# First feed-forward stage: hi and lo operand halves fused into one 512-column matmul over a full PSUM bank, with the combination tiles reworked

A Trainium2 kernel in Tile, reviewed for correctness before it was run.

## The reference

~~~python
import jax
import jax.numpy as jnp
from jax import lax
import numpy as np
D_MODEL = 2048
BATCH = 1
SEQ = 512
DEPTH = 1
CHUNK = 64
Q_BLOCK = 128
MIX_WIDTH = D_MODEL
HG_WIDTH = MIX_WIDTH // 2
SB_WIDTH = MIX_WIDTH - HG_WIDTH
HG_HEAD_DIM = 128
HG_HEADS = HG_WIDTH // HG_HEAD_DIM
SB_HEAD_DIM = 128
SB_HEADS = SB_WIDTH // SB_HEAD_DIM
D_FF = -(-(8 * D_MODEL) // (3 * 256)) * 256
IN_COLS = 4 * HG_WIDTH + 3 * SB_WIDTH
IN_SPLITS = (HG_WIDTH, 2 * HG_WIDTH, 3 * HG_WIDTH, 4 * HG_WIDTH,
             4 * HG_WIDTH + SB_WIDTH, 4 * HG_WIDTH + 2 * SB_WIDTH)
N_MOD = 6
EPS = 1e-6
TINY = 1e-30
kernel_name = "hymba_hgrn2_stickbreaking_adaln_trunk"
def rms_norm(x, g):
    xf = x.astype(jnp.float32)
    y = xf * lax.rsqrt(jnp.mean(xf * xf, axis=-1, keepdims=True) + EPS)
    return (y * g.astype(jnp.float32)).astype(x.dtype)
def hgrn2_mixer(q, f_logit, v, g, lb, out_g):
    bsz, seq, _ = q.shape
    n_chunks = seq // CHUNK
    f32 = jnp.float32
    lb = lb.astype(f32)
    fl = f_logit.astype(f32)
    q_act = jax.nn.silu(q.astype(f32))
    forget = lb + (1.0 - lb) * jax.nn.sigmoid(fl)
    log_f = jnp.log(jnp.maximum(forget, TINY))
    key = (1.0 - lb) * jax.nn.sigmoid(-fl)
    def to_chunks(t):
        return t.reshape(bsz, n_chunks, CHUNK, HG_HEADS, HG_HEAD_DIM).transpose(1, 0, 3, 2, 4)
    causal = jnp.tril(jnp.ones((CHUNK, CHUNK), dtype=bool))[:, :, None]
    def chunk_step(state, inp):
        q_c, k_c, v_c, lf_c = inp
        b = jnp.cumsum(lf_c, axis=2)
        diff = b[:, :, :, None, :] - b[:, :, None, :, :]
        decay = jnp.where(causal, jnp.exp(jnp.where(causal, diff, 0.0)), 0.0)
        scores = jnp.einsum('bhtd,bhsd,bhtsd->bhts', q_c, k_c, decay)
        o_intra = jnp.einsum('bhts,bhsv->bhtv', scores, v_c)
        o_inter = jnp.einsum('bhtd,bhdv->bhtv', q_c * jnp.exp(b), state)
        b_last = b[:, :, -1, :]
        k_to_end = k_c * jnp.exp(b_last[:, :, None, :] - b)
        state = jnp.exp(b_last)[..., None] * state + jnp.einsum('bhsd,bhsv->bhdv', k_to_end, v_c)
        return state, o_intra + o_inter
    state0 = jnp.zeros((bsz, HG_HEADS, HG_HEAD_DIM, HG_HEAD_DIM), f32)
    _, o = lax.scan(chunk_step, state0,
                    (to_chunks(q_act), to_chunks(key), to_chunks(v.astype(f32)), to_chunks(log_f)))
    o = o.transpose(1, 0, 3, 2, 4).reshape(bsz, seq, HG_HEADS, HG_HEAD_DIM)
    o = rms_norm(o, out_g.reshape(HG_HEADS, HG_HEAD_DIM))
    return o.reshape(bsz, seq, HG_WIDTH) * jax.nn.silu(g.astype(f32))
def stick_breaking_mixer(q, k, v, q_g, k_g, out_g):
    bsz, seq, _ = q.shape
    f32 = jnp.float32
    def heads(t):
        return t.astype(f32).reshape(bsz, seq, SB_HEADS, SB_HEAD_DIM).transpose(0, 2, 1, 3)
    qh = rms_norm(heads(q), q_g)
    kh = rms_norm(heads(k), k_g)
    vh = heads(v)
    key_pos = jnp.arange(seq)
    scale = SB_HEAD_DIM ** -0.5
    def query_block(blk):
        q0 = blk * Q_BLOCK
        qb = lax.dynamic_slice_in_dim(qh, q0, Q_BLOCK, axis=2)
        z = jnp.einsum('bhqd,bhkd->bhqk', qb, kh) * scale
        q_pos = q0 + jnp.arange(Q_BLOCK)
        earlier = key_pos[None, :] < q_pos[:, None]
        log_keep = jnp.where(earlier, jax.nn.log_sigmoid(-z), 0.0)
        log_keep_between = lax.cumsum(log_keep, axis=3, reverse=True) - log_keep
        a = jnp.where(earlier, jnp.exp(jax.nn.log_sigmoid(z) + log_keep_between), 0.0)
        return jnp.einsum('bhqk,bhkv->bhqv', a, vh)
    o = lax.map(query_block, jnp.arange(seq // Q_BLOCK))
    o = o.transpose(1, 0, 3, 2, 4).reshape(bsz, seq, SB_HEADS, SB_HEAD_DIM)
    o = rms_norm(o, out_g.reshape(SB_HEADS, SB_HEAD_DIM))
    return o.reshape(bsz, seq, SB_WIDTH)
def setup_inputs(seed: int = 0) -> dict:
    key = jax.random.key(seed)
    ks = jax.random.split(key, 16)
    f32 = jnp.float32
    def normal(k, shape, scale):
        return jax.random.normal(k, shape, f32) * scale
    def gain(k, shape):
        return 1.0 + 0.02 * jax.random.normal(k, shape, f32)
    return {
        'x': normal(ks[0], (BATCH, SEQ, D_MODEL), 1.0),
        'c': normal(ks[1], (BATCH, D_MODEL), 1.0),
        'norm1_g': gain(ks[2], (DEPTH, D_MODEL)),
        'w_in': normal(ks[3], (DEPTH, D_MODEL, IN_COLS), D_MODEL ** -0.5),
        'hg_lb_logits': normal(ks[4], (DEPTH, HG_WIDTH), 0.5),
        'hg_out_g': gain(ks[5], (DEPTH, HG_WIDTH)),
        'sb_q_g': gain(ks[6], (DEPTH, SB_HEAD_DIM)),
        'sb_k_g': gain(ks[7], (DEPTH, SB_HEAD_DIM)),
        'sb_out_g': gain(ks[8], (DEPTH, SB_WIDTH)),
        'w_out': normal(ks[9], (DEPTH, MIX_WIDTH, D_MODEL), MIX_WIDTH ** -0.5),
        'norm2_g': gain(ks[10], (DEPTH, D_MODEL)),
        'w_ffn_in': normal(ks[11], (DEPTH, D_MODEL, 2 * D_FF), D_MODEL ** -0.5),
        'w_ffn_out': normal(ks[12], (DEPTH, D_FF, D_MODEL), D_FF ** -0.5),
        'w_ada': normal(ks[13], (DEPTH, D_MODEL, N_MOD * D_MODEL), 0.5 * D_MODEL ** -0.5),
        'b_ada': normal(ks[14], (DEPTH, N_MOD * D_MODEL), 0.01),
    }
def reference(x, c, norm1_g, w_in, hg_lb_logits, hg_out_g, sb_q_g, sb_k_g, sb_out_g,
              w_out, norm2_g, w_ffn_in, w_ffn_out, w_ada, b_ada):
    lb_soft = jax.nn.softmax(hg_lb_logits.astype(jnp.float32), axis=0)
    lower_bounds = jnp.cumsum(lb_soft, axis=0) - lb_soft[0]
    cond = jax.nn.silu(c)
    for layer in range(DEPTH):
        mod = cond @ w_ada[layer] + b_ada[layer]
        sh1, sc1, g1, sh2, sc2, g2 = [m[:, None, :] for m in jnp.split(mod, N_MOD, axis=-1)]
        h = rms_norm(x, norm1_g[layer]) * (1.0 + sc1) + sh1
        proj = h @ w_in[layer]
        hg_q, hg_f, hg_i, hg_g, sb_q, sb_k, sb_v = jnp.split(proj, IN_SPLITS, axis=-1)
        o_hg = hgrn2_mixer(hg_q, hg_f, hg_i, hg_g, lower_bounds[layer], hg_out_g[layer])
        o_sb = stick_breaking_mixer(sb_q, sb_k, sb_v, sb_q_g[layer], sb_k_g[layer], sb_out_g[layer])
        mixed = jnp.concatenate([o_hg, o_sb], axis=-1).astype(x.dtype) @ w_out[layer]
        x = x + g1 * mixed
        h = rms_norm(x, norm2_g[layer]) * (1.0 + sc2) + sh2
        gate, up = jnp.split(h @ w_ffn_in[layer], 2, axis=-1)
        x = x + g2 * ((jax.nn.silu(gate) * up) @ w_ffn_out[layer])
    return x
_drawn_inputs = setup_inputs
def setup_inputs(seed=0):
    import zlib
    import numpy as np
    out = dict(_drawn_inputs(seed))
    spreads = {}
    factors = {'norm1_g': 8.0,
     'hg_out_g': 8.0,
     'sb_q_g': 8.0,
     'sb_k_g': 8.0,
     'sb_out_g': 8.0,
     'norm2_g': 8.0,
     'b_ada': 4.489}
    for name, (base, spread) in spreads.items():
        noise = np.random.default_rng([zlib.crc32(name.encode()), seed]).standard_normal(out[name].shape)
        drawn = base * np.exp(spread * noise) if base else spread * noise
        out[name] = jnp.asarray(drawn.astype(out[name].dtype))
    for name, factor in factors.items():
        out[name] = (out[name] * factor).astype(out[name].dtype)
    return out
~~~

## The kernel before

This version passed the check below.

Parts that the change does not touch are left out, as marked.

~~~python
from contextlib import ExitStack
from functools import partial
import numpy as np
import concourse.bass as bass
import concourse.tile as tile
from concourse import mybir
from concourse._compat import with_exitstack
F32 = mybir.dt.float32
F32R = mybir.dt.float32r
U8 = mybir.dt.uint8
BF16 = mybir.dt.bfloat16
AF = mybir.ActivationFunctionType
ALU = mybir.AluOpType
P = 128
D = 2048
KT = 16
T = 512
NH = 8
FF = 5632
FM = 44
HT = 256
HALF = 8
CHUNKS = (3, 3, 4, 4, 4, 4)
ORDER = (2, 1, 7, 6, 4, 5, 3)
AHEAD = 300
SC2_EARLY = 8
HG_TASKS = 8
EARLY = 3
Y = {"norm": 7.0, "qk": 5.0, "z": 4.0, "aA": 10.0, "oA": 2.0, "aB": 4.5, "oB": 2.5,
     "base": 6.5, "level": 2.2, "r1": 3.0, "r2": 2.4, "ho": 1.8,
     "settle": 20.0, "shrow": 6.0, "fix": 2.6, "hgtask": 30.0, "task": 5.0}
EPS = 1e-6
TINY = 1e-30
LN_TINY_CAP = 44.0
NEG = -1e30
POS_OF_TRUE = [0, 2, 1, 3]
TRUE_OF_POS = [0, 2, 1, 3]
C_BADA, C_N1, C_N2, C_LB, C_HGO, C_SBO, C_QG, C_KG = 0, 96, 112, 128, 136, 144, 152, 153
N_SMALL = 154
# ... lines 40 to 98 left out
def trunk(ctx, tc, a):
    nc = tc.nc
    V, S, G = nc.vector, nc.scalar, nc.gpsimd
    clock = Clock()
    PE = Timed(nc.tensor, clock)
    const = ctx.enter_context(tc.tile_pool(name="const", bufs=1))
    wp = ctx.enter_context(tc.tile_pool(name="wp", bufs=3))
    xctx = ctx.enter_context(ExitStack())
    xop = xctx.enter_context(tc.tile_pool(name="xop", bufs=1, side="right"))
    hp = ctx.enter_context(tc.tile_pool(name="hp", bufs=1))
    dram = ctx.enter_context(tc.tile_pool(name="dram", bufs=1, space=bass.MemoryType.DRAM))
    psum = ctx.enter_context(tc.tile_pool(name="psum", bufs=4, space=bass.MemoryType.PSUM))
    def acc(name):
        return psum.tile([P, T], F32, tag="acc", name=name)
    def att(name):
        return psum.tile([P, T], F32, tag="att", name=name, bufs=2)
    def att2(name):
        return psum.tile([P, 2 * T], F32, tag="att2", name=name, bufs=1)
    cond = const.tile([P, D], F32, name="cond")
    small = const.tile([P, N_SMALL], F32, name="small")
    ones = const.tile([P, P], F32, name="ones")
    G.memset(ones, 1.0)
    one = ones[:, 0:1]
    epsb = const.tile([P, 1], F32, name="epsb")
    G.memset(epsb, EPS)
    lead = const.tile([P, 2], F32, name="lead")
    left = [KT] * 6
    mod = const.tile([P, 96], F32, name="mod")
    gain1 = const.tile([P, KT], F32, name="gain1")
    gain2 = const.tile([P, KT], F32, name="gain2")
    rcol = const.tile([P, 4], F32, name="rcol")
    ident2 = const.tile([P, P], F32, name="ident2")
    def small_col(base, i=0):
        return small[:, base + i:base + i + 1]
    def raw_tile(shape, name):
        return wp.tile(shape, F32, tag="raw", name=name, bufs=4)
    def row_load(src, name):
        w = raw_tile([P, D], name)
        nc.sync.dma_start(w, src)
# ... lines 138 to 157 left out
    def mcol(comp, k):
        assert comp == SC1 or not left[comp]
        return mod[:, comp * KT + k:comp * KT + k + 1]
    def load(src, shape, name):
        r = raw_tile(shape, name + "r")
        nc.sync.dma_start(r, src)
        return r
    spare, count = [], [0]
    def split(r, shape, name):
# ... lines 167 to 169 left out
        else:
            hi = wp.tile(shape, F32R, tag="hi", name=name + "h")
            lo = wp.tile(shape, F32R, tag="lo", name=name + "l")
# ... lines 173 to 175 left out
        return hi, lo
    def weights(src, shape, name):
        return split(load(src, shape, name), shape, name)
    def three(out, whi, wlo, xhi, xlo, start, stop):
        PE.matmul(out, whi, xhi, start=start, stop=False)
        PE.matmul(out, whi, xlo, start=False, stop=False)
# ... lines 182 to 186 left out
    def rstd_small(pool, ss, n, name):
        av = pool.tile([P, n], F32, tag=f"av{n}", name=f"av{name}")
        y = pool.tile([P, n], F32, tag=f"y{n}", name=f"y{name}")
        tmp = pool.tile([P, n], F32, tag=f"tm{n}", name=f"tm{name}")
# ... lines 191 to 195 left out
    def rstd_wide(pool, ss, ps, name, tags, bufs, y):
        PE.matmul(ps, ones, ss, start=True, stop=True)
        av, tmp = (pool.tile([P, T], F32, tag=tag, name=f"w{i}{name}", bufs=bufs) for i, tag in enumerate(tags))
# ... lines 199 to 202 left out
    hhi = hp.tile([P, KT, T], F32R, tag="hhi", name="hhi")
    hlo = hp.tile([P, KT, T], F32R, tag="hlo", name="hlo")
    xo = xop.tile([P, KT, T], F32, tag="xo", name="xo")
    vctx = ctx.enter_context(ExitStack())
    vp = vctx.enter_context(tc.tile_pool(name="vp", bufs=1))
    cst = vp.tile([P, 5, P], F32, name="cst")
    msk = vp.tile([P, 7, 2, P], U8, name="msk")
    ident = cst[:, 0]
    vh = vp.tile([P, 4, 1024], F32, name="vh")
    scr = vp.tile([P, 4, T], F32, name="scr")
    sbx = ExitStack()
    sb = sbx.enter_context(tc.tile_pool(name="sb", bufs=2))
    ss1 = sb.tile([P, 4, P], F32, tag="orow", name="ss1", bufs=1).rearrange("p a b -> p (a b)")
# ... lines 216 to 230 left out
    for k in range(KT):
        xk = xo[:, k]
        if k == 0:
# ... lines 234 to 239 left out
            whi = wp.tile([P, 1024], F32R, tag="hi", name="wi0h")
            wlo = wp.tile([P, 1024], F32R, tag="lo", name="wi0l")
# ... lines 242 to 257 left out
        else:
            sq = sb.tile([P, T], F32, tag="qT" if k % 2 else "kT", name=f"sq{k}", bufs=1)
# ... lines 260 to 278 left out
    def sb_project(h):
# ... lines 280 to 298 left out
        else:
            rows = sb.tile([P, 4, 384], F32, tag="rows", name=f"rows{h}")
# ... lines 301 to 306 left out
    qkg = const.tile([P, 2], F32, name="qkg")
    def row_norm_scale(o_ps, name, pool, tp=None):
        ss = pool.tile([P, 4], F32, tag="oss", name=f"oss{name}")
        orow = pool.tile([P, 4, P], F32, tag="orow" if pool is sb else "rc", name=f"orow{name}", bufs=1)
# ... lines 311 to 320 left out
    seg = sb.tile([P, 1280], BF16, name="seg", bufs=1)
# ... lines 322 to 325 left out
    def sb_prepare(h):
# ... lines 327 to 330 left out
        ss = sb.tile([P, 8], F32, tag="ss", name=f"ss{h}")
        junk = sb.tile([P, P], F32, tag="colm", name=f"junk{h}", bufs=2)
# ... lines 333 to 338 left out
    def sb_attend(h):
# ... lines 340 to 344 left out
        qT = sb.tile([P, 4, P], F32, tag="qT", name=f"qT{h}", bufs=1)
        kT = sb.tile([P, 4, P], F32, tag="kT", name=f"kT{h}", bufs=1)
# ... lines 347 to 351 left out
        L = sb.tile([P, 1280], F32, tag="L", name=f"L{h}", bufs=1)
        I = sb.tile([P, 1280], F32, tag="I", name=f"I{h}", bufs=1)
# ... lines 354 to 388 left out
        for grp, (tiles, offs, width, Lg, Ig) in enumerate(groups):
# ... lines 390 to 392 left out
            for i, off in zip(tiles, offs):
                for b in range(i + 1):
                    src = Lg if b % 2 else Ig
                    PE.transpose(tp[:, nb * P:nb * P + P], src[:, off + b * P:off + b * P + P], ident)
                    nb += 1
            aT = Lg
            S.copy(aT, tp[:, 0:width])
            yield Y["oB"] if grp else Y["oA"]
            if grp == 0:
                o_ps = att(f"sbo{h}")
            nb = 0
            for i in tiles:
# ... lines 405 to 411 left out
    def sb_tail(h, o_ps):
        while h and h - 1 not in done:
            yield 0.5
        tp = yield from row_norm_scale(o_ps, f"sb{h}", sb)
        S.activation(xo[:, 8 + h], tp, AF.Identity, scale=small_col(C_SBO, h))
        done.add(h)
    def tasks_every(gap, items):
# ... lines 419 to 423 left out
    rb = sb.tile([P, T], F32, tag="I", name="rb1", bufs=1)
    def first_norm():
        ps = att("ssum")
        rstd_wide(sb, ss1, ps, "n1", ("qT", "L"), 1, rb)
        for k in range(KT):
            V.tensor_mul(xo[:, k], xo[:, k], rb)
        yield 6.0
        tp = att("rcolT")
        for t in range(4):
            PE.transpose(tp[:, t * P:t * P + P], rb[:, t * P:t * P + P], ident)
        for t in range(4):
            V.tensor_copy(rcol[:, t:t + 1], tp[:, t * P:t * P + 1])
    clock.start(tasks_every(3.7, [partial(ada, SH1, k) for k in range(KT)]))
    clock.start(first_norm())
    sb_project(0)
    sb_project(1)
    for k in range(KT):
        xk = xo[:, k]
        S.activation(xk, xk, AF.Identity, scale=gain1[:, k:k + 1], bias=mcol(SH1, k))
        S.copy(hhi[:, k], xk)
        V.tensor_sub(hlo[:, k], xk, hhi[:, k].bitcast(F32))
    V.tensor_scalar(qkg[:, 0:1], small_col(C_QG), P ** -0.5, None, op0=ALU.mult)
    V.tensor_copy(qkg[:, 1:2], small_col(C_KG))
    shrow = xo[:, 0:4].rearrange("p a b -> p (a b)")
    ba = const.tile([P, 14], F32, name="ba")
    def spread(dst, cols, n0, n1):
        n = n1 - n0
        tp = att(f"spread{n1}")
        PE.transpose(tp[0:n, 0:P], cols[:, n0:n1], ident)
        row = sb.tile([P, P], F32, tag="colm", name=f"row{n1}_{n}", bufs=2)
        S.copy(row[0:n], tp[0:n, 0:P])
        d = dram.tile([n, P], F32, name=f"drow{n1}_{n}")
        nc.sync.dma_start(d, row[0:n])
        nc.sync.dma_start(dst[:, 0:n * P], bass.AP(tensor=d.tensor, offset=d.offset, ap=[[0, P], [1, n * P]]))
    def fix(j):
        gemv(row_load(a["w_fix"][j], f"fix{j}"), shrow, ba[:, j:j + 1])
    def settle(n0, n1, slot, dst, h=None):
        brow = xo[:, slot]
        yield Y["settle"]
        spread(brow, ba, n0, n1)
        for t in range(4):
            V.scalar_tensor_tensor(dst[:, t], dst[:, t], rcol[:, t:t + 1], brow[:, 0:(n1 - n0) * P],
                                   op0=ALU.mult, op1=ALU.add)
        if h is not None:
# ... lines 468 to 502 left out
    lbt = const.tile([P, NH], F32, name="lbt")
    oml = const.tile([P, NH], F32, name="oml")
# ... lines 505 to 507 left out
    lbs = const.tile([P, NH], F32, name="lbs")
# ... lines 509 to 511 left out
    V.tensor_scalar(oml, lbt, -1.0, 1.0, op0=ALU.mult, op1=ALU.add)
    def mtile(src, name, xhi, xlo, out, nk=KT):
        n = 0
        raw = load(src, [P, nk, P], name)
        for c0 in range(0, nk, HALF):
            w = min(HALF, nk - c0)
            whi, wlo = split(raw[:, c0:c0 + w], [P, w, P], f"{name}_{c0}")
            for kk in range(w):
                three(out, whi[:, kk], wlo[:, kk], xhi[:, c0 + kk], xlo[:, c0 + kk], n == 0, n == nk - 1)
                n += 1
                clock.run()
    def silu_into(dst, src, s):
        S.activation(s, src, AF.Abs)
        S.activation(s, s, AF.Exp, scale=-1.0)
        S.activation(s, s, AF.Ln, bias=one)
        V.scalar_tensor_tensor(s, src, 0.0, s, op0=ALU.min, op1=ALU.subtract)
        S.activation(s, s, AF.Exp)
        V.tensor_mul(dst, src, s)
    def hg_project(h, R, KEY, Q):
        f = acc(f"hgf{h}")
        mtile(a["w_hg"][h, 0], f"whf{h}", hhi, hlo, f)
        T1, LS = scr[:, 0], scr[:, 1]
# ... lines 534 to 546 left out
        V.tensor_sub(R, R, LS)
        q = acc(f"hgq{h}")
        mtile(a["w_hg"][h, 1], f"whq{h}", hhi, hlo, q)
        silu_into(Q, q, scr[:, 2])
    def hg_gate(h, SG):
        g = acc(f"hgg{h}")
        mtile(a["w_hg"][h, 2], f"whg{h}", hhi, hlo, g)
        silu_into(SG, g, scr[:, 0])
    def hg_attend(h, lf, K, Q):
        Pf = lf
        Sf = hg.tile([P, T], F32, tag="Sf", name=f"Sf_{h}")
        dgs = hg.tile([P, 4, P], F32, tag="dgs", name=f"dgs{h}")
# ... lines 559 to 561 left out
        def half(tname, m, n):
            return hg.tile([P, 2, T // 4 // m, m], F32, tag=tname, name=f"{tname}{h}_{n}", bufs=2)
# ... lines 564 to 571 left out
        EP = half("EP", 1, "b")
        EN = half("ES", 1, "b")
# ... lines 574 to 580 left out
        yield Y["base"]
        ps = att(f"b{h}")
        for t in range(4):
            ts_ = slice(t * P, t * P + P)
            PE.matmul(ps[:, ts_], KB2[:, ts_], QB2[:, ts_], start=True, stop=True)
        def grow(m):
            tot_odd = view(Pf, 2 * m - 1, [[257 - 2 * m, 2], [2 * m, P // m], [0, m]])
# ... lines 588 to 594 left out
        while m <= 64:
            EP = half("EP", m, li)
            ES = half("ES", m, li)
            S.activation(EP, odd(Pf, m), AF.Exp)
            S.activation(ES, even(Sf, m), AF.Exp)
            QB = hg.tile([P, 256], F32, tag="QB", name=f"QB{h}_{li}", bufs=2)
            KB = hg.tile([P, 256], F32, tag="KB", name=f"KB{h}_{li}", bufs=2)
# ... lines 602 to 604 left out
            yield Y["level"]
            ps = att(f"l{h}_{li}")
            for r in range(2):
                rs = slice(r * P, r * P + P)
                PE.matmul(ps[:, rs], KB[:, rs], QB[:, rs], start=True, stop=True)
            waiting = (li, ps, 2)
            grow(m)
            m *= 2
            li += 1
        def quarter(tname, n):
            return hg.tile([P, 2, P], F32, tag=tname, name=f"{tname}{h}_{n}", bufs=2)
        EP, ES = quarter("EP", "r"), quarter("ES", "r")
        S.activation(EP, Pf[:, 256:512], AF.Exp)
        S.activation(ES, Sf[:, 0:256], AF.Exp)
        QB, KB = quarter("QB", "r"), quarter("KB", "r")
# ... lines 620 to 622 left out
        yield Y["r1"]
        ps1 = att(f"r1{h}")
        for r in range(2):
            PE.matmul(ps1[:, r * P:r * P + P], KB[:, r], QB[:, r], start=True, stop=True)
        EP2, ES2 = quarter("EP", "w"), quarter("ES", "w")
        S.activation(EP2[:, 0], Pf[:, 128:256], AF.Exp)
# ... lines 629 to 631 left out
        QB, KB = quarter("QB", "w"), quarter("KB", "w")
        V.tensor_mul(QB, view(Q, 128, [[256, 2], [1, P]]), EP2)
        V.tensor_mul(KB, view(K, 0, [[256, 2], [1, P]]), ES2)
        yield Y["r2"]
        ps2 = att(f"r2{h}")
        for r in range(2):
            PE.matmul(ps2[:, r * 256:r * 256 + 256], KB[:, r], QB, start=True, stop=True)
        rc = hg.tile([P, 6, P], F32, tag="rc", name=f"rc{h}")
        S.copy(rc[:, 0:2], ps1[:, 0:256])
        S.copy(rc[:, 2:6], ps2)
        yield Y["ho"]
        wide = att2(f"hgo{h}")
# ... lines 644 to 655 left out
    def hg_tail(h, wide):
        tp = yield from row_norm_scale(wide[:, 0:T], f"hg{h}", hg, wide[:, T:2 * T])
        while h not in gates:
            yield 0.5
        SG = gates[h]
        V.scalar_tensor_tensor(xo[:, h], tp, small_col(C_HGO, h), SG, op0=ALU.mult, op1=ALU.mult)
        finished.add(h)
    queued, gates, finished = {}, {}, set()
    def hg_heads():
        for h in range(NH):
            while h not in queued:
                yield 0.5
            yield from hg_attend(h, *queued[h])
    held = tuple(xo[:, i] for i in range(4, 7))
    hg_project(0, *held)
    clock.until(lambda: len(done) == NH)
    sbx.close()
    hgx = ExitStack()
    hg = hgx.enter_context(tc.tile_pool(name="hg", bufs=1))
# ... lines 675 to 677 left out
    for h in range(NH):
        if h:
            clock.until(lambda: h < 3 or h - 2 in finished)
            held = tuple(hg.tile([P, T], F32, tag=n, name=f"{n}_{h}", bufs=2) for n in ("R", "KEY", "Q"))
            hg_project(h, *held)
        queued[h] = held
        clock.run()
        SG = hg.tile([P, T], F32, tag="SG", name=f"SG_{h}", bufs=2)
        hg_gate(h, SG)
        gates[h] = SG
    ohi = hp.tile([P, KT, T], F32R, tag="hhi", name="ohi")
    olo = hp.tile([P, KT, T], F32R, tag="hlo", name="olo")
    last = NH - 1
    def split_o(k):
        S.copy(ohi[:, k], xo[:, k])
        V.tensor_sub(olo[:, k], xo[:, k], ohi[:, k].bitcast(F32))
    for k in list(range(8, 16)) + list(range(last)):
        split_o(k)
    wo, wo_n, wo_w, wo_raw = {}, {}, {}, {}
    def wo_part(m, c0, ks):
        if m not in wo:
            wo[m], wo_n[m] = acc(f"wo{m}"), 0
        if (m, c0) not in wo_w:
            if m not in wo_raw:
                wo_raw[m] = load(a["w_out"][m], [P, KT, P], f"wo{m}")
            wo_w[m, c0] = split(wo_raw[m][:, c0:c0 + 8], [P, 8, P], f"wo{m}_{c0}")
        whi, wlo = wo_w[m, c0]
        for k in ks:
            n = wo_n[m]
            three(wo[m], whi[:, k - c0], wlo[:, k - c0], ohi[:, k], olo[:, k], n == 0, n == KT - 1)
            wo_n[m] += 1
            clock.run()
# ... lines 710 to 720 left out
    x1 = xop.tile([P, KT, T], F32, tag="xo", name="x1")
    fh = ctx.enter_context(tc.tile_pool(name="fh", bufs=1, reuse_waits="tile"))
    fg = ctx.enter_context(tc.tile_pool(name="fg", bufs=1, reuse_waits="tile"))
    fctx = ctx.enter_context(ExitStack())
    ft = fctx.enter_context(tc.tile_pool(name="ft", bufs=4, reuse_waits="tile"))
    x1d = dram.tile([P, KT, T], F32, name="x1d")
    ss2 = ft.tile([P, T], F32, tag="ss2", name="ss2", bufs=2)
    rest = rest[HG_TASKS:]
    def add_square(m):
        if m == 0:
            S.activation(ss2, x1[:, m], AF.Square)
        else:
            sq = ft.tile([P, T], F32, tag="t", name=f"sq2_{m}")
            S.activation(sq, x1[:, m], AF.Square)
            V.tensor_add(ss2, ss2, sq)
    def load_x(m):
        xr = ft.tile([P, T], F32, tag="t", name=f"xr{m}")
        nc.sync.dma_start(xr, a["x"][:, m])
        return xr
    for m in range(KT - 1):
# ... lines 741 to 749 left out
        add_square(m)
        for _ in range(2 if m < 14 and len(rest) > 14 - m else 1):
            if rest:
                rest.pop(0)()
    early = fh.tile([P, 2, HALF, 2, HT], F32R, tag="b1", name="opA")
    H = {1: early[:, 0], 2: early[:, 1], 3: fg.tile([P, HALF, 2, HT], F32R, tag="b22", name="opD")}
    parts = {}
    def block(kh, th, j):
        return x1[:, kh * HALF + j, th * HT:th * HT + HT]
    def split_to(p, j, src):
        S.copy(H[p][:, j, 0], src)
        V.tensor_sub(H[p][:, j, 1], src, H[p][:, j, 0].bitcast(F32))
    def normed(kh, th, j):
        k, hs = kh * HALF + j, slice(th * HT, th * HT + HT)
        V.tensor_mul(x1[:, k, hs], x1[:, k, hs], rb[:, hs])
        S.activation(x1[:, k, hs], x1[:, k, hs], AF.Identity, scale=gain2[:, k:k + 1], bias=mcol(SH2, k))
    def make_first(j):
        for kh in range(2):
            normed(kh, 0, j)
            split_to(1 + kh, j, block(kh, 0, j))
            parts[kh, 0, j] = H[1 + kh][:, j, 0], H[1 + kh][:, j, 1]
    def make_second(j):
        normed(0, 1, j)
        t = ft.tile([P, 2, HT], F32R, tag="t", name=f"b12_{j}")
        S.copy(t[:, 0], block(0, 1, j))
        V.tensor_sub(t[:, 1], block(0, 1, j), t[:, 0].bitcast(F32))
        parts[0, 1, j] = t[:, 0], t[:, 1]
        normed(1, 1, j)
        split_to(3, j, block(1, 1, j))
        parts[1, 1, j] = H[3][:, j, 0], H[3][:, j, 1]
    def product(out, w, p, first=False):
        whi, wlo = w
        for j in range(HALF):
            PE.matmul(out, whi[:, j], H[p][:, j, 0], start=first and j == 0, stop=False, skip_group_check=True)
            PE.matmul(out, whi[:, j], H[p][:, j, 1], start=False, stop=False, skip_group_check=True)
            PE.matmul(out, wlo[:, j], H[p][:, j, 0], start=False, stop=j == HALF - 1, skip_group_check=True)
    m = KT - 1
    halves = (slice(0, HT), slice(HT, T))
    xr = load_x(m)
    w8 = weights(a["w_out"][m][:, 8:16], [P, 8, P], f"wo{m}_8")
    w0 = weights(a["w_out"][m][:, 0:8], [P, 8, P], f"wo{m}_0")
    rb = ft.tile([P, T], F32, tag="ss2", name="rb2", bufs=2)
    for i, hs in enumerate(halves):
        out = acc(f"wo{m}h{i}")[:, 0:HT]
        n = 0
        for c0, (whi, wlo) in ((8, w8), (0, w0)):
            for kk in range(8):
                three(out, whi[:, kk], wlo[:, kk], ohi[:, c0 + kk, hs], olo[:, c0 + kk, hs], n == 0, n == KT - 1)
                n += 1
        V.scalar_tensor_tensor(x1[:, m, hs], out, mcol(G1, m), xr[:, hs], op0=ALU.mult, op1=ALU.add)
        nc.sync.dma_start(x1d[:, m, hs], x1[:, m, hs])
        sq = ft.tile([P, HT], F32, tag="t", name=f"sql{i}")
        S.activation(sq, x1[:, m, hs], AF.Square)
        ps = att(f"ssum2{i}")[:, 0:HT]
        PE.matmul(ps, ones, ss2[:, hs], start=True, stop=False)
        PE.matmul(ps, ones, sq, start=False, stop=True)
        av = ft.tile([P, HT], F32, tag="t", name=f"av2{i}")
        tmp = ft.tile([P, HT], F32, tag="t", name=f"tmp2{i}")
# ... lines 808 to 812 left out
        if i == 0:
            for k in range(EARLY):
                make_first(k)
    for j in range(HALF):
        if j >= EARLY:
            make_first(j)
        make_second(j)
    first = [[acc(f"ff{j}")[:, 0:HT] for j in range(4)], [att(f"ff{j + 4}")[:, 0:HT] for j in range(2)]]
    wide = att2("ff6")
    first[1] += [wide[:, 0:HT], wide[:, T:T + HT]]
    wc = {}
    def first_part(c, i):
        if c not in wc:
            wc[c] = weights(a["w_ff"][c], [P, 4, 2, P], f"wff{c}")
        whi, wlo = wc[c]
        for kh in range(2):
            xhi, xlo = parts[kh, i, c]
            for j in range(4):
                three(first[i][j], whi[:, j, kh], wlo[:, j, kh], xhi, xlo, c == 0 and kh == 0, c == HALF - 1 and kh == 1)
    held = raw_tile([P, 4, T], "held")
    def hold(i):
        for f in range(2):
            S.activation(held[:, 2 * f, halves[i]], first[i][2 * f], AF.Silu)
            S.copy(held[:, 2 * f + 1, halves[i]], first[i][2 * f + 1])
    for c in range(HALF + 1):
        if c < HALF:
            first_part(c, 0)
        if c > 0:
            first_part(c - 1, 1)
        if c == HALF - 1:
            with tc.high_priority(offset=AHEAD):
                hold(0)
    late = hp.tile([P, 2, HALF, 2, HT], F32R, tag="hhi", name="opB")
    later = hp.tile([P, 2, HALF, 2, HT], F32R, tag="hlo", name="opC")
    H.update({6: late[:, 0], 7: late[:, 1], 5: later[:, 0], 4: later[:, 1]})
    for j in range(HALF):
        V.tensor_sub(block(0, 0, j), block(0, 1, j), block(0, 0, j))
        t2 = ft.tile([P, HT], F32, tag="t", name=f"t2_{j}")
        V.tensor_sub(t2, block(1, 1, j), block(0, 0, j))
        split_to(6, j, t2)
        V.tensor_sub(block(1, 0, j), block(1, 0, j), t2)
    for j in range(HALF):
        V.tensor_sub(block(0, 1, j), block(1, 1, j), block(0, 1, j))
        split_to(7, j, block(0, 1, j))
    for j in range(HALF):
        split_to(5, j, block(0, 0, j))
    for j in range(HALF):
        split_to(4, j, block(1, 0, j))
    fctx.close()
    xctx.close()
    tctx = ctx.enter_context(ExitStack())
    tp = tctx.enter_context(tc.tile_pool(name="tp", bufs=2, side="right", reuse_waits="tile"))
    rp = tctx.enter_context(tc.tile_pool(name="rp", bufs=1, side="right", reuse_waits="tile"))
    opd = [dram.tile([P, 7, n, 2 * HT], F32, name=f"opd{c}") for c, n in enumerate(CHUNKS)]
    starts = [sum(CHUNKS[:c]) for c in range(len(CHUNKS))]
    def halves_of(r):
        return r[:, 0:HALF], r[:, HALF:KT]
    def operand(raw, name):
        return split(raw, [P, HALF, P], name)
    def tap(src, name):
        t = tp.tile([P, HT], F32, tag="tap", name=name, bufs=4)
        with tc.high_priority(offset=2 * AHEAD):
            S.copy(t, src)
        return t
    units = [(c, i) for c in range(len(CHUNKS)) for i in range(2)]
    places, blocks = [], [{} for _ in units]
    def place(n):
        n %= 11
        return places[0][:, n] if n < 4 else places[1][:, n - 4] if n < 7 else places[2][:, n - 7]
    def load_op(c, q):
        if c < len(CHUNKS):
            nc.sync.dma_start(place(7 * c + q)[:, 0:CHUNKS[c]].bitcast(F32),
                              opd[c][:, ORDER[q] - 1].rearrange("p n (h t) -> p n h t", h=2))
    def load_y(u, b):
        if u == len(units):
            return
        c, i = units[u]
        n = CHUNKS[c]
        t = raw_tile([P, n, T], f"wfo{u}_{b}") if b % 2 == 0 else yraw[u > 0][:, b // 2, 0:n]
        nc.sync.dma_start(t, a["w_fo"][i, b][:, starts[c]:starts[c] + n])
        blocks[u][b] = t
    yraw = []
    def begin_second():
        places.append(fh.tile([P, 4, 4, 2, HT], F32R, tag="b1", name="opsA"))
        load_op(0, 0)
        load_y(0, 2)
        load_op(0, 1)
        load_y(0, 0)
        yraw.append(hp.tile([P, 3, 4, T], F32, tag="hhi", name="yraw0"))
        load_y(0, 1)
        load_y(0, 3)
        load_op(0, 2)
        load_op(0, 3)
        places.append(hp.tile([P, 4, 4, 2, HT], F32R, tag="hlo", name="opsB"))
        for q in range(4, 7):
            load_op(0, q)
        yraw.append(fg.tile([P, 2, 4, T], F32, tag="b22", name="yraw"))
    rest += [partial(ada, G2, k) for k in range(KT)]
    forms = {}
    def keep(f, sg, up):
        sgv, upv = (t.rearrange("p (h t) -> p h t", h=2) for t in (sg, up))
        if f % 2 == 0:
            forms[0] = rp.tile([P, 8, HT], F32, tag="forms", name=f"forms{f}", bufs=1)
        R = forms[0]
        if f % 2 == 0:
            V.tensor_mul(R[:, 0:8:7], sgv, upv)
            return
        V.tensor_mul(R[:, 1:4:2], sgv, upv)
        n = f // 2
        c = max(c for c in range(len(CHUNKS)) if starts[c] <= n)
        def sums(a):
            if a == 0:
                V.tensor_add(R[:, 4], R[:, 7], R[:, 3])
                V.tensor_sub(R[:, 5], R[:, 4], R[:, 0])
            else:
                V.tensor_sub(R[:, 6], R[:, 0], R[:, 7])
                V.tensor_sub(R[:, 2], R[:, 1], R[:, 5])
        def parts(a, b):
            q = slice(a, b)
            if f < FM - 1:
                hi = tp.tile([P, b - a, HT], F32R, tag="fhi", name=f"fhi{f}_{a}", bufs=1)
            else:
                hi = cond[:, a * HT:b * HT].rearrange("p (q t) -> p q t", q=b - a).bitcast(F32R)
            S.copy(hi, R[:, q])
            V.tensor_sub(R[:, q].bitcast(F32R), R[:, q], hi.bitcast(F32))
            for i, t in enumerate((hi.bitcast(F32), R[:, q])):
                nc.sync.dma_start(opd[c][:, q, n - starts[c], i * HT:i * HT + HT], t)
        later.extend([partial(sums, 0), partial(sums, 1), partial(parts, 0, 3), partial(parts, 3, 5), partial(parts, 5, 7)])
    later = []
    def one_later():
        if later:
            later.pop(0)()
    def spare_here(shape, name):
        return [tp.tile(shape, F32R, tag=t, name=name + t, bufs=1) for t in ("hi2", "lo2")]
    spare.append(spare_here)
    count[0] = 0
    with tc.high_priority(offset=AHEAD):
        hold(1)
    for f in range(2):
        keep(f, held[:, 2 * f], held[:, 2 * f + 1])
    for f in range(2, FM):
        A11, A12 = halves_of(load(a["w_fi"][f, 0], [P, KT, P], f"wg{f}"))
        A21, A22 = halves_of(load(a["w_fi"][f, 1], [P, KT, P], f"wu{f}"))
        S1 = tp.tile([P, HALF, P], F32, tag="sum", name=f"ffS{f}", bufs=3)
        A, B, C = acc(f"ffA{f}")[:, 0:HT], acc(f"ffB{f}")[:, 0:HT], att(f"ffC{f}")[:, 0:HT]
        w1, w2 = operand(A11, f"ff{f}_1"), operand(A12, f"ff{f}_2")
        with tc.high_priority(offset=AHEAD):
            V.tensor_add(S1, A21, A22)
            V.tensor_sub(A21, A11, A21)
            V.tensor_sub(A11, S1, A11)
            V.tensor_sub(A12, A12, A11)
        product(A, w1, 1, True)
        ta = tap(A, f"a{f}")
        one_later()
        product(B, w2, 2, True)
        one_later()
        product(A, operand(A11, f"ff{f}_6"), 6)
        tb = tap(A, f"b{f}")
        one_later()
        product(C, operand(A21, f"ff{f}_7"), 7, True)
        t_c = tap(C, f"c{f}")
        one_later()
        product(A, operand(S1, f"ff{f}_5"), 5)
        tu = tap(A, f"u{f}")
        one_later()
        product(C, operand(A22, f"ff{f}_4"), 4)
        one_later()
        product(A, operand(A12, f"ff{f}_3"), 3)
        sg = tp.tile([P, T], F32, tag="sg", name=f"sg{f}", bufs=2)
        up = tp.tile([P, T], F32, tag="up", name=f"up{f}", bufs=1)
        with tc.high_priority(offset=2 * AHEAD if f == FM - 1 else 0):
            V.tensor_add(sg[:, 0:HT], B, ta)
            S.activation(sg[:, 0:HT], sg[:, 0:HT], AF.Silu)
            V.tensor_add(up[:, HT:T], tu, t_c)
            V.tensor_add(up[:, 0:HT], C, tb)
            S.activation(sg[:, HT:T], A, AF.Silu)
        if f == FM - 1:
            begin_second()
        with tc.high_priority(offset=2 * AHEAD if f == FM - 1 else 0):
            keep(f, sg, up)
        if rest:
            rest.pop(0)()
    while later:
        one_later()
    tctx.close()
    more = places[1][:, 3].rearrange("p n h t -> p (n h t)")
    def spare_there(shape, name):
        n = shape[1] * shape[2]
        return [more[:, i * 1024:i * 1024 + n].rearrange("p (k d) -> p k d", k=shape[1]) for i in range(2)]
    spare[0] = spare_there
    zp = ctx.enter_context(tc.tile_pool(name="zp", bufs=1, side="right", reuse_waits="tile"))
    T2 = zp.tile([P, 4, T], F32, name="T2")
    zp.tile([P, 512], F32, name="gap")
    O = zp.tile([P, 4, D], F32, name="O")
    A = [att(f"foA{j}") for j in range(2)]
    B = [[acc(f"foB{i}{j}") for j in range(2)] for i in range(2)]
    wide = att2("foC")
    C = [wide[:, 0:T], wide[:, T:2 * T]]
    taps = [0]
    last_c = len(CHUNKS) - 1
    def multiply(out, c, q, raw, first, u, sums):
        n = CHUNKS[c]
        x = place(7 * c + q)
        for k0 in range(0, n, 2):
            w = min(2, n - k0)
            with tc.high_priority(offset=AHEAD):
                for d, e, g in sums:
                    V.tensor_sub(*(t[:, k0:k0 + w] for t in (d, e, g)))
            whi, wlo = split(raw[:, k0:k0 + w], [P, w, T], f"wfo{u}_{q}_{k0}")
            for j in range(2):
                js = slice(j * P, j * P + P)
                for kk in range(w):
                    k = k0 + kk
                    flags = dict(stop=False, skip_group_check=True)
                    PE.matmul(out[j], x[:, k, 0, js], whi[:, kk], start=first and k == 0, **flags)
                    PE.matmul(out[j], x[:, k, 0, js], wlo[:, kk], start=False, **flags)
                    flags["stop"] = k == n - 1
                    PE.matmul(out[j], x[:, k, 1, js], whi[:, kk], start=False, **flags)
    def onto(dst, src, first):
        if first:
            with tc.high_priority(offset=2 * AHEAD):
                S.copy(dst, src)
            return
        t = cond[:, taps[0] % 4 * T:taps[0] % 4 * T + T]
        taps[0] += 1
        with tc.high_priority(offset=2 * AHEAD):
            S.copy(t, src)
        V.tensor_add(dst, dst, t)
    slots, turn, outs = [], [0], []
    def emit_out(m, th):
        ps = slots[turn[0] % len(slots)]
        turn[0] += 1
        src = O[:, 2 * th:2 * th + 2, m * P:m * P + P]
        for j in range(2):
            PE.transpose(ps[:, j * P:j * P + P], src[:, j], ident2)
        xr = place(7 * (last_c + 1) + m // 4).bitcast(F32).rearrange("p n h t -> p n (h t)")[:, m % 4, th * HT:th * HT + HT]
        V.scalar_tensor_tensor(src, ps.rearrange("p (j t) -> p j t", j=2), mcol(G2, m),
                               xr.rearrange("p (j t) -> p j t", j=2), op0=ALU.mult, op1=ALU.add)
        nc.sync.dma_start(a["y"][m][:, th * HT:th * HT + HT].rearrange("p (j t) -> p j t", j=2), src)
    def some_out(n):
        for _ in range(min(n, len(outs))):
            emit_out(*outs.pop(0))
    for u, (c, i) in enumerate(units):
        def dst(th, j, dh):
            return O[:, 2 * th + j, dh * 1024 + i * T:dh * 1024 + i * T + T]
        def ready(th, dh):
            if c == last_c:
                outs.extend((8 * dh + 4 * i + m, th) for m in range(4))
        first, final = c == 0, c == last_c
        if final and i == 0:
            for g in range(4):
                nc.sync.dma_start(place(7 * c + 7 + g).bitcast(F32).rearrange("p n h t -> p n (h t)"), x1d[:, 4 * g:4 * g + 4])
# ... lines 1065 to 1068 left out
        for q, p in enumerate(ORDER):
# ... lines 1070 to 1072 left out
            if p == 7:
                with tc.high_priority(offset=AHEAD):
                    for k0 in range(0, CHUNKS[c], 2):
                        ks = slice(k0, min(k0 + 2, CHUNKS[c]))
                        V.tensor_sub(y[0][:, ks], y[1][:, ks], y[0][:, ks])
            multiply(out, c, q, raw, p in (1, 7) or p == 2 and first, u, sums)
            if final:
                some_out(3)
            for j in range(2):
                if p == 1:
                    onto(dst(0, j, 0), A[j], first)
                    if final:
                        V.tensor_add(dst(0, j, 0), B[i][j], dst(0, j, 0))
                elif p == 7:
                    onto(dst(1, j, 1), C[j], first)
                elif p == 6:
                    onto(dst(1, j, 0), A[j], first)
                elif p == 4:
                    V.tensor_add(dst(1, j, 0), C[j], dst(1, j, 0))
                elif p == 5:
                    onto(dst(1, j, 1), A[j], False)
                elif p == 3:
                    if first:
                        S.copy(dst(0, j, 1), A[j])
                    else:
                        V.tensor_add(dst(0, j, 1), A[j], dst(0, j, 1))
            if p == 1:
                ready(0, 0)
# ... lines 1101 to 1108 left out
            if u == 0 and q == 6:
                places.append(hp.tile([P, 4, 4, 2, HT], F32R, tag="hhi", name="opsC"))
            if q < 4 and i == (c == 0):
                load_op(c + 1, q)
            if i == 1 and 1 <= q < 4:
                load_op(c + 1, q + 3)
    some_out(len(outs))
def kernel(**inputs):
# ... lines 1117 to 1131 left out
    w_fi = np.stack([mtiles(wf[:, :FF], KT), mtiles(wf[:, FF:], KT)], axis=1)
    w_ff = w_fi[0:2].reshape(4, P, 2, HALF, P).transpose(3, 1, 0, 2, 4)
    w_fo = get["w_ffn_out"][0].reshape(FM // 2, 2, P, 2, 2, T).transpose(4, 1, 3, 2, 0, 5).reshape(2, 4, P, FM // 2, T)
    def cols(v):
# ... lines 1136 to 1154 left out
    }
    nc = bacc.Bacc("TRN2", target_bir_lowering=False, num_devices=1, dynamic_dma_scratch_size=256)
    args = {n: nc.dram_tensor(f"in_{n}", v.shape, mybir.dt.from_np(v.dtype), kind="ExternalInput").ap()
            for n, v in arrays.items()}
    args["y"] = nc.dram_tensor("out_y", (KT, P, T), F32, kind="ExternalOutput").ap()
# ... lines 1160 to 1167 left out
~~~

## The change

Each of the seven block products in the gate/up stage used three 256-column matmuls per k-tile. The operand stores its hi and lo parts side by side, so one 512-column matmul with `whi` now produces hi·hi in the left half of the bank and hi·lo in the right half, and a 256-column matmul with `wlo` adds lo·hi to the right half. Weight loads per k-tile are therefore shared better. Partial sums are tapped at full width into one `Z` tile per column block, and a single strided add folds the two halves before the Silu and the multiply in `keep`.

~~~diff
--- before.py
+++ after.py
@@ -779,11 +779,11 @@
         parts[1, 1, j] = H[3][:, j, 0], H[3][:, j, 1]
     def product(out, w, p, first=False):
         whi, wlo = w
         for j in range(HALF):
-            PE.matmul(out, whi[:, j], H[p][:, j, 0], start=first and j == 0, stop=False, skip_group_check=True)
-            PE.matmul(out, whi[:, j], H[p][:, j, 1], start=False, stop=False, skip_group_check=True)
-            PE.matmul(out, wlo[:, j], H[p][:, j, 0], start=False, stop=j == HALF - 1, skip_group_check=True)
+            both = H[p][:, j].rearrange("p h t -> p (h t)")
+            PE.matmul(out, whi[:, j], both, start=first and j == 0, stop=False, skip_group_check=True)
+            PE.matmul(out[:, HT:T], wlo[:, j], H[p][:, j, 0], start=False, stop=j == HALF - 1, skip_group_check=True)
     m = KT - 1
     halves = (slice(0, HT), slice(HT, T))
     xr = load_x(m)
     w8 = weights(a["w_out"][m][:, 8:16], [P, 8, P], f"wo{m}_8")
@@ -868,13 +868,11 @@
     def halves_of(r):
         return r[:, 0:HALF], r[:, HALF:KT]
     def operand(raw, name):
         return split(raw, [P, HALF, P], name)
-    def tap(src, name):
-        t = tp.tile([P, HT], F32, tag="tap", name=name, bufs=4)
+    def tap(dst, src):
         with tc.high_priority(offset=2 * AHEAD):
-            S.copy(t, src)
-        return t
+            S.copy(dst, src)
     units = [(c, i) for c in range(len(CHUNKS)) for i in range(2)]
     places, blocks = [], [{} for _ in units]
     def place(n):
         n %= 11
@@ -909,9 +907,9 @@
         yraw.append(fg.tile([P, 2, 4, T], F32, tag="b22", name="yraw"))
     rest += [partial(ada, G2, k) for k in range(KT)]
     forms = {}
     def keep(f, sg, up):
-        sgv, upv = (t.rearrange("p (h t) -> p h t", h=2) for t in (sg, up))
+        sgv, upv = sg, up
         if f % 2 == 0:
             forms[0] = rp.tile([P, 8, HT], F32, tag="forms", name=f"forms{f}", bufs=1)
         R = forms[0]
         if f % 2 == 0:
@@ -948,45 +946,47 @@
     count[0] = 0
     with tc.high_priority(offset=AHEAD):
         hold(1)
     for f in range(2):
-        keep(f, held[:, 2 * f], held[:, 2 * f + 1])
+        keep(f, *(held[:, 2 * f + i].rearrange("p (h t) -> p h t", h=2) for i in range(2)))
     for f in range(2, FM):
         A11, A12 = halves_of(load(a["w_fi"][f, 0], [P, KT, P], f"wg{f}"))
         A21, A22 = halves_of(load(a["w_fi"][f, 1], [P, KT, P], f"wu{f}"))
-        S1 = tp.tile([P, HALF, P], F32, tag="sum", name=f"ffS{f}", bufs=3)
-        A, B, C = acc(f"ffA{f}")[:, 0:HT], acc(f"ffB{f}")[:, 0:HT], att(f"ffC{f}")[:, 0:HT]
+        S1 = tp.tile([P, HALF, P], F32, tag="sum", name=f"ffS{f}", bufs=2)
+        A, B, C = acc(f"ffA{f}"), acc(f"ffB{f}"), att(f"ffC{f}")
+        Z = tp.tile([P, 4, T], F32, tag="Z", name=f"Z{f}", bufs=2)
+        c7 = tp.tile([P, T], F32, tag="c7", name=f"c7_{f}", bufs=1)
         w1, w2 = operand(A11, f"ff{f}_1"), operand(A12, f"ff{f}_2")
         with tc.high_priority(offset=AHEAD):
             V.tensor_add(S1, A21, A22)
             V.tensor_sub(A21, A11, A21)
             V.tensor_sub(A11, S1, A11)
             V.tensor_sub(A12, A12, A11)
         product(A, w1, 1, True)
-        ta = tap(A, f"a{f}")
+        tap(Z[:, 0], A)
         one_later()
         product(B, w2, 2, True)
         one_later()
         product(A, operand(A11, f"ff{f}_6"), 6)
-        tb = tap(A, f"b{f}")
+        tap(Z[:, 2], A)
         one_later()
         product(C, operand(A21, f"ff{f}_7"), 7, True)
-        t_c = tap(C, f"c{f}")
+        tap(c7, C)
         one_later()
         product(A, operand(S1, f"ff{f}_5"), 5)
-        tu = tap(A, f"u{f}")
+        tap(Z[:, 3], A)
         one_later()
         product(C, operand(A22, f"ff{f}_4"), 4)
         one_later()
         product(A, operand(A12, f"ff{f}_3"), 3)
-        sg = tp.tile([P, T], F32, tag="sg", name=f"sg{f}", bufs=2)
-        up = tp.tile([P, T], F32, tag="up", name=f"up{f}", bufs=1)
         with tc.high_priority(offset=2 * AHEAD if f == FM - 1 else 0):
-            V.tensor_add(sg[:, 0:HT], B, ta)
-            S.activation(sg[:, 0:HT], sg[:, 0:HT], AF.Silu)
-            V.tensor_add(up[:, HT:T], tu, t_c)
-            V.tensor_add(up[:, 0:HT], C, tb)
-            S.activation(sg[:, HT:T], A, AF.Silu)
+            V.tensor_add(Z[:, 0], B, Z[:, 0])
+            V.tensor_add(Z[:, 3], Z[:, 3], c7)
+            V.tensor_add(Z[:, 2], C, Z[:, 2])
+            S.copy(Z[:, 1], A)
+            V.tensor_add(Z[:, :, 0:HT], Z[:, :, 0:HT], Z[:, :, HT:T])
+            S.activation(Z[:, 0:2, 0:HT], Z[:, 0:2, 0:HT], AF.Silu)
+        sg, up = Z[:, 0:2, 0:HT], Z[:, 2:4, 0:HT]
         if f == FM - 1:
             begin_second()
         with tc.high_priority(offset=2 * AHEAD if f == FM - 1 else 0):
             keep(f, sg, up)
~~~

## The check

The check is the build for the chip, then a run in the instruction-level simulator with its race detector on. The run must end, and the outputs must be finite and agree with the reference within bounds. The ways it can end:

A. it passes
B. a data race: two accesses to the same memory (SBUF, PSUM or DRAM) that nothing orders, a PSUM bank conflict among them
C. a semaphore race: a wait that different increments can meet, or an increment or clear that is not ordered with a wait and can change what the wait sees
D. deadlock or hang: instructions wait on each other for ever, whether the build finds the cycle, the simulator stops, or the run times out
E. NaN or inf turns up in an output or on the way
F. wrong values: finite, but they differ from the reference by more than the check allows
G. a read of memory that was never written or still holds another tile's data, or an access out of bounds
H. the build refuses the kernel: no space, an operand or instruction that the hardware rules do not allow, or a check of the builder such as low-precision accumulation
I. the chip stops the program with an error

## The review, before the run

**SBUF space: least trusted.** Per-partition bytes while `tp` and `rp` are open, from the visible tile lines with 32-byte padding:
- const: 10656.
- wp: 4·8192 + 6·4096 = 57344.
- hp: 65536.
- fh: 32768, and fg: 16384. The left side totals 182688.
- `tp`: `fhi` 3072, `hi2`/`lo2` 8192, `sum` 2·4096, `Z` 2·8192, `c7` 2048, giving 37888.
- `rp`: `forms` 8192.

The total is 228768. The old layout needed 224672. The Trainium skill's SBUF page gives 224 KiB (229376) active per partition. With `dynamic_dma_scratch_size=256`, read as bytes per partition, 229120 remain. The new layout fits with about 350 bytes left, less any small builder constants.

The stick-breaking phase (const, wp, hp, xop, vp, sb) counts to 228000 and already builds. Cutting `sum` to `bufs=2` is what makes the new layout fit; three buffers would reach 232864.

**PSUM contents.** `acc` and `att` tiles are [P, T] fp32, exactly one bank.
- With `first` and `j == 0`, the `whi` matmul writes all 512 columns with `start`. The full-width taps therefore read no unwritten column.
- The `wlo` matmul into `out[:, HT:T]` follows on the same engine with `start=False` and adds there.
- Products 6, 5, 3 on A and 4 on C continue with `start=False`, as before.

**Stop flag.** Only the right half ever receives `stop=True`. The skill's PSUM page says `last_mm` has no observable effect and a synchronised mid-group read is allowed. Every matmul here carries `skip_group_check=True`, and the old code already resumed these sums after a stop. A small risk of a builder or simulator objection remains.

**Operand view.** Every `H[p]` is [P, HALF, 2, HT], so `H[p][:, j].rearrange("p h t -> p (h t)")` is contiguous over 512 F32R columns. Moving operands 512 wide in F32R are already used in `three`.

**Algebra.**
- `Z[:, 0]` is A after product 1, then plus B: the old `B + ta`.
- `Z[:, 2]` is A after product 6, then plus C: the old `C + tb`.
- `Z[:, 3]` is A after product 5, plus `c7`: the old `tu + t_c`.
- `Z[:, 1]` is the final A.

The fold `Z[:, :, 0:HT] + Z[:, :, HT:T]` comes before the Silu on `Z[:, 0:2, 0:HT]`, so the nonlinearity sees complete sums. `sg` and `up` are [P, 2, HT] in half order 0, 1, which is what `R[:, 0:8:7]` and `R[:, 1:4:2]` expect. The first two f values reach the same shape through the rearranged `held`.

**Ordering and slots.**
- Taps read A before the next product accumulates; Tile orders this on the same tile. A(f+2) waits for the last reader of an earlier `acc` tile, such as `S.copy(Z[:, 1], A)` of f.
- `Z(f)` needs `Z(f-2)` released by the multiply in `keep(f-2)`, which is earlier in the code.
- `c7(f)` with one buffer waits for the `Z[:, 3]` add of f-1, which needs only earlier taps.
- `sum` with two buffers waits for the product-5 split of f-2.
- `forms` is freed as before: five `later` items against six `one_later` calls per trip.

No wait points forward in the code, so no slot cycle appears.

**Reused regions.** The wider right side overlaps more of the released `ft`. `zp` later needs 43008 bytes where `tp` and `rp` held 46080. Tile waits for releases, and all of those accessors precede.

**Engine rules.** The adds with B and C take one PSUM input and one SBUF input. The fold is in place with identical input and output patterns, and all operands start at partition 0. Everything here is fp32.

**Numerics.** The same three product terms are kept; the cross terms are accumulated separately and added in fp32. No new source of inf or NaN appears.

Chances: A 81, B 2, C 1, D 3, E 1, F 2, G 2, H 7, I 1.

Forecast: A

## The result

The version passed the check. It also gave the right result on a Trainium2 chip.

## An earlier try

An earlier version of this change was refused by the build:

~~~text
ValueError: Not enough space for pool "rp" with 8 kb per partition, max_allocated=0 in MemoryType.SB. There was 4.1875 kb per partition left
  Pool allocated at kernel.py:865
  line 1161, in kernel: trunk(tc, args)
~~~

From that version to this one:

~~~diff
--- before.py
+++ after.py
@@ -945,19 +945,19 @@
     spare.append(spare_here)
     count[0] = 0
     with tc.high_priority(offset=AHEAD):
         hold(1)
     for f in range(2):
         keep(f, *(held[:, 2 * f + i].rearrange("p (h t) -> p h t", h=2) for i in range(2)))
     for f in range(2, FM):
         A11, A12 = halves_of(load(a["w_fi"][f, 0], [P, KT, P], f"wg{f}"))
         A21, A22 = halves_of(load(a["w_fi"][f, 1], [P, KT, P], f"wu{f}"))
-        S1 = tp.tile([P, HALF, P], F32, tag="sum", name=f"ffS{f}", bufs=3)
+        S1 = tp.tile([P, HALF, P], F32, tag="sum", name=f"ffS{f}", bufs=2)
         A, B, C = acc(f"ffA{f}"), acc(f"ffB{f}"), att(f"ffC{f}")
         Z = tp.tile([P, 4, T], F32, tag="Z", name=f"Z{f}", bufs=2)
         c7 = tp.tile([P, T], F32, tag="c7", name=f"c7_{f}", bufs=1)
         w1, w2 = operand(A11, f"ff{f}_1"), operand(A12, f"ff{f}_2")
         with tc.high_priority(offset=AHEAD):
             V.tensor_add(S1, A21, A22)
             V.tensor_sub(A21, A11, A21)
             V.tensor_sub(A11, S1, A11)
             V.tensor_sub(A12, A12, A11)
~~~

## Which parts matter

Each of these was run through the same check:

- the change without its part at lines 783 to 785 (from `PE.matmul(out, whi[:, j], H[p][:, j, 0], start=first and j == 0, stop=`) of the kernel before: was refused by the build ("AssertionError: matmul output free dimension mismatch: expected 256 (rhs free dimension), but got 512 /   line 1161, in kernel: trunk(tc, args) /   line 964, in trunk: product(A, w1, 1, True)")

## Why

**SBUF space.** This is where the change came closest to failing.

- The earlier try kept `S1` at `bufs=3`. The build refused it: `Not enough space for pool "rp" with 8 kb per partition`, with `4.1875 kb per partition left`.
- The only difference to this version is `bufs=2` on `S1`. One buffer of `[P, HALF, P]` in fp32 is 8·128·4 = 4096 bytes, or 4 kb.
- By arithmetic, 8.1875 kb is then left for a pool of 8 kb, a margin of 192 bytes per partition. One more small tile in a pool open at that point could break the build again (not run).

**The two widths move together.** With the old three matmuls left in `product`, the build stopped at `product(A, w1, 1, True)` with `expected 256 (rhs free dimension), but got 512`. The full-bank `A`, `B` and `C` therefore need the 512-column `both`. No new PSUM is used, because `acc` and `att` already allocated `[P, T]`; the old code only sliced it.

**What the bank holds.** The first `whi` matmul has `start` and writes all 512 columns. The matmul into `out[:, HT:T]` has `start=False` and adds to the right half only.

The Trainium skill's page "PSUM — Partial Sum Buffer" says that `first_mm` clears the written bits of the whole 2 KiB bank. Had the `wlo` matmul also carried `start`, it would have overwritten hi·lo, and the left half would have lost its sum at the next `whi` matmul (not run). The same page says `last_mm` has no observable effect on hardware, so a `stop` that reaches only the right half does no harm on the chip; for the simulator, every matmul in `product` carries `skip_group_check=True`.

**Order of fold and Silu.** Each `Z` row carries two partial sums. They are joined by `V.tensor_add(Z[:, :, 0:HT], Z[:, :, 0:HT], Z[:, :, HT:T])`, and only then does `AF.Silu` read `Z[:, 0:2, 0:HT]`. Applying Silu to each half first would give finite wrong values (not run).

**Taps between products.** `A` goes on accumulating through products 1, 6, 5 and 3. Each `tap` reads the full bank before the next `product(A, ...)`, and Tile orders accesses to one tile. A tap of only `HT` columns would have left the cross terms out of the tapped `Z` row, whose right half the full-width adds and the fold still read (not run).

**Slots.** None of the new waits points forward in the code:

- For `Z` with two buffers, the last reader is the multiply in `keep`. It stands at the end of trip f-2, before the first write in trip f.
- For `c7` with one buffer, `V.tensor_add(Z[:, 3], Z[:, 3], c7)` stands in trip f-1, before `tap(c7, C)` of trip f.
- For `S1` with two buffers, the split for product 5 stands in trip f-2, before `V.tensor_add(S1, A21, A22)` of trip f.

**Shape at `keep`.** `sg` and `up` arrive as `[P, 2, HT]`. The two blocks taken from `held` are rearranged to the same shape at the call, which matches `sgv, upv = sg, up`.

**What is not settled.** The passing run covers the bank contents, the fold and the slots as a whole; none was tested alone. Nothing shown says whether the change is faster.

## On a chip

The version also ran on a Trainium2 chip and gave the right result, so no question about values is left open for that run. The partial `stop` flag did no visible harm in that run. Timing rests on nothing shown.

## The review in hindsight

The forecast was right, and the deciding step was the byte count. The review named SBUF space as least trusted and stated that "Cutting `sum` to `bufs=2` is what makes the new layout fit; three buffers would reach 232864". The earlier try and the passing run together confirm that two buffers fit and three do not; the figure 232864 itself is not confirmed by the build message.

The margin was somewhat too generous. The review gave "about 350 bytes left, less any small builder constants"; the build message implies 192. The difference of 160 bytes may lie in lines left out or in the builder's own allocations, and the caveat points the right way.

The review closed the remaining risks with code: `start` over the full width, the fold ahead of the Silu, and slot waits that reach only backwards. Nothing shown contradicts those steps. It did not consider that the builder checks output width against moving width, but the code satisfied that check.

## What to carry to other kernels

When a change widens or adds tiles in a pool, add up every pool open at that point in bytes per partition and count `bufs` in; here one 4096-byte buffer decided between a refused build and a pass. When a matmul's moving operand is widened, widen its output slice in the same change and check every reader of it: the build refuses a mismatch between output and moving widths, but nothing shown says that it would catch a reader left narrow. When two groups of columns accumulate in one PSUM bank at the same time, check that no matmul after the first one issued into that bank and those quadrants carries `start` while either sum is still open, because on trn2 it clears the written bits of the whole bank in the quadrants it writes.
